# A change to a kernel

A Trainium2 kernel in raw Bass. Each change is traced through the code before it is run; then its result is given, and at the end why.

## The inputs

From the reference program:

~~~python
D_MODEL = 1024
BATCH = 1
SEQ = 2048
DEPTH = 1
CHUNK = 64
EPS = 1e-6
NEG = -1e30
A_HEADS = 8
A_KV_HEADS = 2
A_HEAD_DIM = 64
A_WINDOW = 128
A_WIN_CHUNKS = A_WINDOW // CHUNK
B_HEADS = 8
B_HEAD_DIM = 64
B_KV_RANK = 128
IDX_HEADS = 8
IDX_DIM = 64
TOPK_MAX = 256
Q_BLOCK = 128
REL_BUCKETS = 32
REL_MAX_DIST = 128
N_BIAS_HEADS = A_HEADS + B_HEADS
D_FF = ((-(-8 * D_MODEL // 3)) + 255) // 256 * 256
A_Q_W = A_HEADS * A_HEAD_DIM
A_KV_W = A_KV_HEADS * A_HEAD_DIM
B_Q_W = B_HEADS * B_HEAD_DIM
IDX_Q_W = IDX_HEADS * IDX_DIM
SPLITS = [A_Q_W, A_KV_W, A_KV_W, B_Q_W, B_KV_RANK, IDX_Q_W, IDX_DIM, IDX_HEADS, D_MODEL, D_MODEL]
D_IN = sum(SPLITS)
kernel_name = "hybrid_swa_sink_dsa_gated_trunk"
_drawn_inputs = setup_inputs
def setup_inputs(seed: int = 0) -> dict:
    key = jax.random.key(seed)
    ks = jax.random.split(key, 20)
    f32 = jnp.float32
    def nrm(k, shape, scale):
        return jax.random.normal(k, shape, f32) * scale
    def gain(k, shape):
        return 1.0 + 0.02 * jax.random.normal(k, shape, f32)
    return {
        "x": jax.random.normal(ks[0], (BATCH, SEQ, D_MODEL), f32),
        "norm1_g": gain(ks[1], (DEPTH, D_MODEL)),
        "w_in": nrm(ks[2], (DEPTH, D_MODEL, D_IN), D_MODEL ** -0.5),
        "rel_bias": nrm(ks[3], (REL_BUCKETS, N_BIAS_HEADS), 0.5),
        "sinks": nrm(ks[4], (DEPTH, A_HEADS), 0.5),
        "kv_norm_g": gain(ks[5], (DEPTH, B_KV_RANK)),
        "w_uk": nrm(ks[6], (DEPTH, B_KV_RANK, B_HEAD_DIM), B_KV_RANK ** -0.5),
        "w_uv": nrm(ks[7], (DEPTH, B_KV_RANK, B_HEAD_DIM), B_KV_RANK ** -0.5),
        "w_branch_a": nrm(ks[8], (DEPTH, A_Q_W, D_MODEL), A_Q_W ** -0.5),
        "w_branch_b": nrm(ks[9], (DEPTH, B_Q_W, D_MODEL), B_Q_W ** -0.5),
        "w_out": nrm(ks[10], (DEPTH, D_MODEL, D_MODEL), D_MODEL ** -0.5),
        "norm2_g": gain(ks[11], (DEPTH, D_MODEL)),
        "w_ffn_gate": nrm(ks[12], (DEPTH, D_MODEL, D_FF), D_MODEL ** -0.5),
        "w_ffn_up": nrm(ks[13], (DEPTH, D_MODEL, D_FF), D_MODEL ** -0.5),
        "w_ffn_down": nrm(ks[14], (DEPTH, D_FF, D_MODEL), D_FF ** -0.5),
        "norm_f_g": gain(ks[15], (D_MODEL,)),
    }
def setup_inputs(seed=0):
    import zlib
    import numpy as np
    out = dict(_drawn_inputs(seed))
    spreads = {}
    factors = {'norm1_g': 5.125, 'sinks': 8.0, 'kv_norm_g': 8.0, 'norm2_g': 3.851, 'norm_f_g': 2.862}
    for name, (base, spread) in spreads.items():
        noise = np.random.default_rng([zlib.crc32(name.encode()), seed]).standard_normal(out[name].shape)
        drawn = base * np.exp(spread * noise) if base else spread * noise
        out[name] = __import__('jax').numpy.asarray(drawn.astype(out[name].dtype))
    for name, factor in factors.items():
        out[name] = (out[name] * factor).astype(out[name].dtype)
    return out
~~~

## The kernel

This version passes the check below. Parts that the changes do not touch are left out, as marked.

~~~python
import numpy as np
import concourse.bass as bass
from concourse import mybir
from contextlib import ExitStack
P = 128
ROWS = 512
JT = ROWS // P
HEADS, HD = 8, 64
KVH = 2
NEG = -1e30
EPS = 1e-6
LOWEST = -3e38
# ... lines 13 to 16 left out
FTW = 384
# ... lines 18 to 20 left out
    def made(self, sem, key, by=1):
        self.now[sem.name] = self.now.get(sem.name, 0) + by
        self.seen[(sem.name, key)] = self.now[sem.name]
        return by
    def n(self, sem, key):
        return self.known.get((sem.name, key), 1)
def trunk_program(nc, io, known):
# ... lines 28 to 30 left out
    SEQ, D = x.shape[1], x.shape[2]
    DFF = io["w_ffn_gate"].shape[2]
    NB = SEQ // ROWS
    KT = D // P
    ET = HEADS * HD // P
    FT = DFF // P
    TOPK = min(256, SEQ // 4)
    TK = TOPK // P
    PARTS = [range(a, min(a + SLOTS, FT)) for a in range(0, FT, SLOTS)]
    C = Count(known)
    n, made = C.n, C.made
    w_in = io["w_in"][0]
    COL = dict(aq=0, ak=512, av=640, bq=768, lat=1280, iq=1408, ikw=1920, gate=1992)
    with ExitStack() as ctx:
        top = (nc.sbuf_base + 63) // 64 * 64
        place = [top]
        def at(name, shape, dt, offset):
            return nc.alloc_sbuf_tensor_at(name, shape, dt, offset=offset)
        def new(name, shape, dt):
            size = int(np.prod(shape[1:])) * (2 if dt == bf16 else 4)
            offset = place[0]
            place[0] += (size + 31) // 32 * 32
            return at(name, shape, dt, offset)
# ... lines 54 to 59 left out
        WRAW = [new(f"WRAW{i}", [P, SLOTS, P], f32) for i in range(2)]
        WHI = [new(f"WHI{i}", [P, SLOTS, P], f32r) for i in range(2)]
        WLO = [new(f"WLO{i}", [P, SLOTS, P], f32r) for i in range(2)]
        WUKhi, WUKlo = new("WUKhi", [P, P], f32r), new("WUKlo", [P, P], f32r)
        WUVhi, WUVlo = new("WUVhi", [P, HD], f32r), new("WUVlo", [P, HD], f32r)
# ... lines 65 to 72 stand in the diff
        MX, NM, SN = (new(s, [P, 4, 4], f32) for s in ("MX", "NM", "SN"))
        RS, ES, RR = new("RS", [P, 2, HEADS], f32), new("ES", [P, 2, HEADS], f32), new("RR", [P, 2, HEADS], f32)
        RV = new("RV", [P, ROWS], f32)
        rO, r1, rQ, rM, r3 = region(8192), region(32768), region(16384), region(16384), region(32768)
        rX, rK, rT = region(40960), region(16384), region(16384)
        assert place[0] <= nc.sbuf_usable_end, place[0] - nc.sbuf_usable_end
# ... lines 79 to 84 stand in the diff
        Q = at("Q", [P, HEADS, ROWS], f32r, rQ)
        RB = at("RB", [P, 2, LGW], f32, rM)
        LT, LSQ = at("LT", [P, ROWS], f32, rM + 8192), at("LSQ", [P, ROWS], f32, rM + 10240)
        LThi, LTlo = at("LThi", [P, ROWS], f32r, rM + 12288), at("LTlo", [P, ROWS], f32r, rM + 14336)
        HThi, HTlo = at("HThi", [P, KT, ROWS], f32r, r3), at("HTlo", [P, KT, ROWS], f32r, r3 + 16384)
# ... lines 90 to 93 left out
        MASK0 = at("MASK0", [P, JT, ROWS], bf16, rK)
# ... lines 95 to 100 left out
        FT16 = at("FT16", [HEADS, 2, FTW], f32, r1 + 4096)
# ... lines 102 to 116 left out
        OA = {k: at("OA" + k, [P, 4, HD], f32, r + 2048) for k, r in r_on.items()}
# ... lines 118 to 135 stand in the diff
        LP = [ctx.enter_context(nc.psum_tensor(f"LP{i}", [P, LGW], f32)) for i in range(2)]
        def sem(name):
            return ctx.enter_context(nc.semaphore(name))
        ident_in, const_in, ones_set = sem("ident_in"), sem("const_in"), sem("ones_set")
        ftab_ready, ftab_out, tab_in, taba_ready = (sem(s) for s in ("ftab_ready", "ftab_out", "tab_in", "taba_ready"))
        wu_hi, wu_ready = sem("wu_hi"), sem("wu_ready")
        w_in_sem = [sem(f"w_loaded{i}") for i in range(2)]
        w_hi, w_split = sem("w_hi"), sem("w_split")
        bank_full, logits_full, trans_full = sem("bank_full"), sem("logits_full"), sem("trans_full")
# ... lines 145 to 147 left out
        var_ready, std_ready, rinv_ready = sem("var_ready"), sem("std_ready"), sem("rinv_ready")
        h_ready, h_hi, h_split = sem("h_ready"), sem("h_hi"), sem("h_split")
        q_hi, q_ready = sem("q_hi"), sem("q_ready")
# ... lines 151 to 156 left out
        a_in, b_in, sc_in = sem("a_in"), sem("b_in"), sem("sc_in")
# ... lines 158 to 163 stand in the diff
        masked, negmax, probs, values_done = sem("masked"), sem("negmax"), sem("probs"), sem("values_done")
        pt_hi, pt_ready = sem("pt_hi"), sem("pt_ready")
        o_step, o_ready, ot_ready = sem("o_step"), sem("o_ready"), sem("ot_ready")
        oh_ready, os_ready = sem("oh_ready"), sem("os_ready")
        gated, merged, m_hi, m_split = sem("gated"), sem("merged"), sem("m_hi"), sem("m_split")
        silu_ready, ff_ready, ff_hi, ff_split = (sem(s) for s in ("silu_ready", "ff_ready", "ff_hi", "ff_split"))
        rows_added, rows_squared = sem("rows_added"), sem("rows_squared")
        rows_normed = [sem(f"rows_normed{i}") for i in range(2)]
# ... lines 172 to 175 left out
        def bank(key):
            return BANK[C.known.get(("bank use", key), 0) % 4]
# ... lines 178 to 189 left out
        def weights(w, rows, c0, width=P):
            return w[rows[0] * P:(rows[-1] + 1) * P, c0:c0 + width].rearrange("(k p) c -> p k c", p=P)
        def proj_jobs(b, kind, tiles, width=P):
# ... lines 193 to 199 left out
        def row_jobs(stage, b, w, part):
            return [(rows_job(stage, b, half, q, JT - 1), weights(w, part[2 * q:2 * q + 2], half * ROWS, ROWS))
                    for half in range(D // ROWS) for q in range(len(part) // 2)]
        def projections(b):
# ... lines 204 to 216 stand in the diff
            return jobs
        JOBS = [job for b in range(NB) for job in projections(b)] + [job for b in range(NB) for job in output_jobs(b)]
# ... lines 219 to 248 left out
        def searched(b):
            return [j for j in range(JT) if b * JT + j >= TK]
# ... lines 251 to 253 left out
        def width_of(b, j):
            return (b * JT + j + 1) * P
# ... lines 256 to 263 left out
        def found_at(b, j):
# ... lines 265 to 270 stand in the diff
        for b in range(NB):
# ... lines 272 to 278 left out
        def _(sp):
            def load_x(b):
# ... lines 281 to 286 stand in the diff
                sp.wait_ge(q_ready, n(q_ready, (b, kind, m, 1)))
# ... lines 288 to 346 left out
            def load_scores(b, j):
                w = width_of(b, j)
                made(sc_in, (b, j), 16)
                sp.dma_start(SCD[:, j, 0:w], io["scd"][b, j, :, 0:w]).then_inc(sc_in, 16)
# ... lines 351 to 356 left out
                    skew = bass.AP(io["ft"].tensor, s * HEADS * P * FTW + P - 1, [[FTW - 1, P], [P * FTW, HEADS], [1, BAND]])
# ... lines 358 to 385 left out
            for i, (key, src) in enumerate(JOBS):
# ... lines 387 to 408 stand in the diff
                    if key == ("fd", LAST, b, 1, 1):
                        sp.wait_ge(mask_ready, n(mask_ready, (b + 1, JT - 1)))
# ... lines 411 to 437 left out
        def _(pe):
# ... lines 439 to 441 left out
            def take(kind, sem_, key, use=None):
                given, ring = releases[kind], rings[kind]
                if len(given) >= len(ring):
                    pe.wait_ge(given[-len(ring)][0], n(*given[-len(ring)]))
                C.seen[(kind + " use", use)] = len(given)
                given.append((sem_, key))
                return ring[(len(given) - 1) % len(ring)]
# ... lines 449 to 451 left out
            def three(dst, whi, wlo, mhi, mlo, first, last):
# ... lines 453 to 459 stand in the diff
                k, width = src.shape[1], src.shape[2]
                dst = take("bank", *release, key)[0:width, :]
                pe.wait_ge(w_split, i + 1)
# ... lines 463 to 473 stand in the diff
                    for q in range(len(part) // 2):
# ... lines 475 to 514 left out
            todo, owed = [iter(())], [0]
# ... lines 516 to 533 stand in the diff
                for s, (kind, m) in enumerate(SECOND):
                    if kind == "gate":
                        release = (gate_ready, (b, m))
# ... lines 537 to 660 left out
            for b in range(NB):
# ... lines 662 to 668 left out
                attend(b, "b")
# ... lines 670 to 689 stand in the diff
            SCALE = HD ** -0.5
            def full(key):
                act.wait_ge(bank_full, n(bank_full, key))
# ... lines 693 to 715 left out
            act.dma_start(IDENT[:, :], io["ident"]).then_inc(ident_in, 16)
# ... lines 717 to 728 stand in the diff
                    if j:
# ... lines 730 to 810 left out
            def counts(b):
                if len(searched(b)) > 2:
                    yield
                for it in range(STEPS):
                    act.wait_ge(threshold_set, first_step[b] + it + 1)
                    for j in search_halves(b)[1]:
                        w = width_of(b, j)
                        nc.scalar.activation(mask_of(b)[:, j, 0:w], found_at(b, j)[:, 0:w], ACT.Sign,
# ... lines 819 to 833 stand in the diff
                for k in range(KT):
                    bk = full(("xt", b, k))
                    nc.scalar.activation(HThi[:, k, :], bk[:, :], ACT.Copy, scale=G1[:, k:k + 1]).then_inc(h_hi, made(h_hi, (b, 0, k)))
# ... lines 837 to 847 left out
                for s, (kind, m) in enumerate(SECOND):
# ... lines 849 to 867 left out
                    elif kind == "gate":
# ... lines 869 to 871 left out
                            act.wait_ge(gate_out[m % 2], 16 * g)
# ... lines 873 to 880 stand in the diff
                        act.wait_ge(lat_norm, n(lat_norm, b))
                        nc.scalar.copy(LThi[:, :], LT[:, :]).then_inc(lat_hi, made(lat_hi, b))
# ... lines 883 to 904 left out
            for b in range(NB):
# ... lines 906 to 922 left out
                for m in range(2):
                    for s in range(2):
# ... lines 925 to 931 stand in the diff
                act.wait_ge(bank_full, n(bank_full, ("br", b, KT - 1, 1)))
# ... lines 933 to 935 left out
                def square(stage, half, j):
                    act.wait_ge(rows_added, n(rows_added, (b, stage, half, j)))
                    if last_square[0] is not None:
                        act.wait_ge(rows_squared, n(rows_squared, last_square[0]))
                    last_square[0] = (b, stage, half, j)
# ... lines 941 to 963 stand in the diff
                                         ).then_inc(h_hi, made(h_hi, (b, 1, k)))
                for part in PARTS:
                    for i in part:
                        bk = full(("fg", b, i))
                        if i >= 2:
# ... lines 969 to 987 stand in the diff
            def full(key):
                dve.wait_ge(bank_full, n(bank_full, key))
# ... lines 990 to 1010 left out
            def q_heads(b, kind, m):
                bk = full((kind, b, m))
                dst = Q[:, 2 * m:2 * m + 2, :] if kind == "iq" else QS[QUERIES.index((kind, b, m)) % 2]
                for s in range(2):
# ... lines 1015 to 1017 left out
# ... lines 1018 to 1023 stand in the diff
                own, others = search_halves(b)
                col, own_col, others_col = slice(js[0], JT), slice(own[0], own[-1] + 1), slice(others[0], JT)
                junk = mask_of(b)
                def stepped(ins):
                    step[0] += 1
                    ins.then_inc(topk_step, 1)
                    return step[0]
                def done(ins):
                    dve.wait_ge(topk_step, stepped(ins))
                def count(some, threshold, op):
                    for j in some:
                        w = width_of(b, j)
                        last = stepped(nc.vector.tensor_scalar(junk[:, j, 0:w], found_at(b, j)[:, 0:w], threshold(j), None,
                                                               op, ALU.add, accum_out=CNT[:, j:j + 1]))
                    return last
# ... lines 1039 to 1051 left out
                for it in range(STEPS):
# ... lines 1053 to 1069 left out
                    dve.wait_ge(topk_step, at_take)
                    done(nc.vector.scalar_tensor_tensor(PREF[:, col], TAKE[:, col], bit[:, 0:1], PREF[:, col],
# ... lines 1072 to 1082 stand in the diff
                done(nc.vector.tensor_scalar(CARRY[:, col], LOW[:, col], 16, None, ALU.logical_shift_right))
                stepped(nc.vector.tensor_scalar(LOW[:, col], LOW[:, col], 65535, None, ALU.bitwise_and))
# ... lines 1085 to 1105 stand in the diff
            def attend(b, kind):
                items = units(b, kind)
                def masks(i, s):
# ... lines 1109 to 1127 left out
                    else:
                        if s:
# ... lines 1130 to 1136 stand in the diff
                        return
# ... lines 1138 to 1140 left out
                    if kind == "a":
                        nc.vector.tensor_scalar(NM[:, i % 4, :], MX[:, i % 4, :], -1.0, None, ALU.mult
                                                ).then_inc(o_step, made(o_step, ("nm", u)))
                        last = nc.vector.tensor_tensor(SN[:, i % 4, :], SINK[:, h0:h0 + 4], MX[:, i % 4, :], ALU.subtract)
# ... lines 1145 to 1211 left out
            def sums(b):
                for _, j, h, c, w in score_units(b):
# ... lines 1214 to 1226 left out
                    else:
                        dve.wait_ge(score_added, n(score_added, (b, j, h - 1, c)))
                        ins = nc.vector.scalar_tensor_tensor(s, r, iw, s, ALU.mult, ALU.add)
# ... lines 1230 to 1237 left out
            def project(b):
# ... lines 1239 to 1247 left out
                for s in range(2):
                    dve.wait_ge(k_hi, n(k_hi, (b, "ki", 1)))
                    nc.vector.tensor_tensor(KIlo[s * HD:(s + 1) * HD, rows], bk[0:HD, :], KIhi[0:HD, rows].bitcast(f32),
                                            ALU.subtract).then_inc(k_ready, made(k_ready, (b, "ki", s)))
                if b == 0:
                    for j in range(TK):
# ... lines 1254 to 1260 stand in the diff
                for s, (kind, m) in enumerate(SECOND):
# ... lines 1262 to 1321 left out
            for b in range(NB):
# ... lines 1323 to 1334 left out
                def look(phase, part=None):
                    for _ in range(search_slots(phase, part)):
# ... lines 1337 to 1354 stand in the diff
                        dve.wait_ge(xr_in[j], n(xr_in[j], b))
                    else:
                        dve.wait_ge(rows_added, n(rows_added, (b, before, half, j)))
# ... lines 1358 to 1381 stand in the diff
                                                    ).then_inc(rows_normed[0], made(rows_normed[0], (b, j - 1)))
# ... lines 1383 to 1387 left out
                before = ("wo",)
                for part in PARTS:
# ... lines 1390 to 1416 stand in the diff
                ending[0] = scaled_out(b)
# ... lines 1418 to 1433 left out
    half = P // 2
# ... lines 1435 to 1440 left out
def build(nc, shapes, known):
    f32 = mybir.dt.float32
    io = {name: nc.dram_tensor(f"in_{name}", shape, f32, kind="ExternalInput").ap() for name, shape in shapes.items()}
    io["out"] = nc.dram_tensor("out_0", shapes["x"], f32, kind="ExternalOutput").ap()
    io["ft"] = nc.dram_tensor("ft", (2 * HEADS, P, FTW), f32).ap()
# ... lines 1446 to 1466 left out
~~~

## The check

Each version is built for the chip and then run in the instruction-level simulator with its race detector on. The run must end, and the outputs must be finite and agree with the reference within bounds. A version can fail by a data race, a semaphore race, a deadlock, NaN or inf, wrong values, a read of memory that it has not written, or a refusal by the build. The simulator fills memory that was never written with NaN and refuses most reads of bytes that still belong to an earlier tile. The race detector takes semaphore waits and drains, with what follows from them, as order. Queue order serves between TensorE's matmuls and transposes, except in the row-tile case below; on another engine it does not order a compute instruction's write after an earlier compute instruction's read, whatever the distance. It also counts as data races, when nothing orders them, two engines on one PSUM bank and 32-partition quadrant, reads included; two matmuls from different row tiles of one tiling mode into one bank and quadrant; and two Pool instructions in which different Q7 cores both read or both write the same 16 partitions, the cores being counted from each operand's start partition. A wait on an engine's compute instruction covers its earlier compute instructions. Most reads of SBUF or PSUM bytes last written under another tensor's name are refused, padding included.

## Change 1, to the kernel above

~~~diff
--- before.py
+++ after.py
@@ -65,8 +65,9 @@
         G1, G2 = (new(s, [P, KT], f32) for s in ("G1", "G2"))
         GKV, SINK = new("GKV", [P, 1], f32), new("SINK", [P, HEADS], f32)
         IW = new("IW", [P, JT, HEADS], f32)
-        SS, SQA, SQB = (new(s, [P, JT], f32) for s in ("SS", "SQA", "SQB"))
-        CNT, NEED, SHIFT = (new(s, [P, JT], f32) for s in ("CNT", "NEED", "SHIFT"))
+        SS, SQA, SQB, SQC = (new(s, [P, JT], f32) for s in ("SS", "SQA", "SQB", "SQC"))
+        CNT, NEED = (new(s, [P, JT], f32) for s in ("CNT", "NEED"))
+        BIG, ROOT = new("BIG", [P, 1], f32), new("ROOT", [P, 1], f32)
         PREF, SIGN, THR, TAKE = (new(s, [P, JT], i32) for s in ("PREF", "SIGN", "THR", "TAKE"))
         BIT = [new(f"BIT{i}", [P, 1], i32) for i in range(2)]
         MORE, LOW, CARRY = (new(s, [P, JT], i32) for s in ("MORE", "LOW", "CARRY"))
@@ -79,6 +80,7 @@
         KIhi, KIlo = at("KIhi", [P, SEQ], f32r, rX), at("KIlo", [P, SEQ], f32r, rX + 8192)
         XN = at("XN", [P, JT, D], f32, rX + 16384)
         SC0 = at("SC0", [P, TK, ROWS], f32, rX + 32768)
+        EQ0 = at("EQ0", [P, TK, 2 * ROWS], bf16, rX + 32768)
         IWT = at("IWT", [HEADS, ROWS], f32, rX + 36864)
         CS0 = at("CS0", [P, ROWS], f32, rX + 38912)
         SCP = at("SCP", [P, JT, SEQ], f32, r1)
@@ -118,18 +120,19 @@
         OB = {k: at("OB" + k, [P, 4, HD], f32, r + 3072) for k, r in r_on.items()}
         OTB = at("OTB", [P, ET, ROWS], f32, r3)
         SCD = at("SCD", [P, JT, SEQ], f32, rX)
+        EQD = at("EQD", [P, JT, 2 * SEQ], bf16, rX)
         CSD = at("CSD", [P, SEQ], f32, rX + 32768)
         MASK = at("MASK", [P, JT, SEQ], bf16, rK)
         OThi = [at(f"OThi{i}", [P, ET, ROWS], f32r, r1 + 8192 * i) for i in range(2)]
         OTlo = [at(f"OTlo{i}", [P, ET, ROWS], f32r, r1 + 16384 + 8192 * i) for i in range(2)]
         XH = at("XH", [P, JT, D], f32, r1)
         X1 = at("X1", [P, JT, D], f32, r1 + 16384)
-        SL, FF = at("SL", [P, 2, ROWS], f32, r1), at("FF", [P, 2, ROWS], f32, r1 + 4096)
+        SL = at("SL", [P, 2, ROWS], f32, r1)
         SQJ = at("SQJ", [P, ROWS], bf16, rO)
         GFB = at("GFB", [P, D], f32, r3 + 12288)
         H2hi, H2lo = at("H2hi", [P, KT, ROWS], f32r, rQ), at("H2lo", [P, KT, ROWS], f32r, rM)
         GL = at("GL", [P, 2, 2, ROWS], f32, rM)
-        M1, M2 = at("M1", [P, 2, ROWS], f32, rM + 8192), at("M2", [P, 2, ROWS], f32, rM + 12288)
+        M1 = at("M1", [P, 2, ROWS], f32, rM + 8192)
         MGhi, MGlo = at("MGhi", [P, KT, ROWS], f32r, r3), at("MGlo", [P, KT, ROWS], f32r, r3 + 16384)
         FFhi, FFlo = at("FFhi", [P, SLOTS, ROWS], f32r, r3), at("FFlo", [P, SLOTS, ROWS], f32r, r3 + 16384)
         BANK = [ctx.enter_context(nc.psum_tensor(f"BANK{i}", [P, ROWS], f32)) for i in range(4)]
@@ -158,6 +161,7 @@
         relu_ready, score_added, score_ready = sem("relu_ready"), sem("score_added"), sem("score_ready")
         topk_step, dropped, mask_ready = sem("topk_step"), sem("dropped"), sem("mask_ready")
         threshold_set, tiles_counted = sem("threshold_set"), sem("tiles_counted")
+        found_ready, tile_signed, big_set, root_loaded = sem("found_ready"), sem("tile_signed"), sem("big_set"), sem("root_loaded")
         gate_ready = sem("gate_ready")
         gate_out = [sem(f"gate_out{i}") for i in range(2)]
         gate_in = [[sem(f"gate_in{i}{s}") for s in "ab"] for i in range(2)]
@@ -204,13 +208,12 @@
             jobs = proj_jobs(b, "iq", ET) + proj_jobs(b, "ikw", 1, HD + HEADS) + proj_jobs(b, "lat", 1)
             jobs += proj_jobs(b, "av", 1) + proj_jobs(b, "ak", 1) + proj_jobs(b, "aq", ET) + proj_jobs(b, "bq", ET)
             return jobs + proj_jobs(b, "gate", 2 * KT)
-        BRANCHES = [(0, 0)]
-        for m in range(KT):
-            BRANCHES += [(m + 1, 0)] * (m + 1 < KT) + [(m, 1)]
+        BRANCHES = [(m + i, s) for m in range(0, KT, 2) for s in range(2) for i in range(2)]
         def output_jobs(b):
             jobs = []
-            for m, s in BRANCHES:
-                jobs.append((("br", b, m, s), weights(io[("w_branch_a", "w_branch_b")[s]][0], range(ET), m * P)))
+            for m in range(0, KT, 2):
+                for s, w in enumerate(("w_branch_a", "w_branch_b")):
+                    jobs.append((("br", b, m + 1, s), weights(io[w][0], range(ET), m * P, 2 * P)))
             jobs += row_jobs(("wo",), b, io["w_out"][0], range(KT))
             for part in PARTS:
                 jobs += ffn_jobs(b, part)
@@ -265,6 +268,8 @@
             return SC0[:, j - searched(0)[0], :] if b == 0 else SCD[:, j, :]
         def mask_of(b):
             return MASK0 if b == 0 else MASK
+        def equal_at(b, j):
+            return EQ0[:, j - searched(0)[0], :] if b == 0 else EQD[:, j, :]
         STEPS = 31
         first_step = [0]
         first_count = [0]
@@ -281,6 +286,12 @@
                 for j in range(JT):
                     made(x_in[j], (b, 0), 16)
                     sp.dma_start(XN[:, j, :], x[0, b * ROWS + j * P:b * ROWS + (j + 1) * P, :]).then_inc(x_in[j], 16)
+            def write_table(i):
+                s, q = i // 4, slice(32 * (i % 4), 32 * (i % 4) + 32)
+                if i == 0:
+                    sp.wait_ge(ftab_ready, n(ftab_ready, 1))
+                sp.dma_start(io["ft"][s * HEADS:(s + 1) * HEADS, q], FT16[:, s:s + 1, :].to_broadcast([HEADS, 32, FTW])
+                             ).then_inc(ftab_out, 16)
             def spill_queries(key):
                 kind, b, m = key
                 r = QUERIES.index(key) % 2
@@ -387,22 +398,22 @@
                 k, width = src.shape[1], src.shape[2]
                 if LAG <= i < PROJ:
                     spill(JOBS[i - LAG][0])
+                if 10 <= i < 26 and i % 2:
+                    write_table((i - 10) // 2)
                 first_attention(i - PROJ + len(projections(NB - 1)))
                 if i >= 2:
                     sp.wait_ge(w_split, i - 1)
-                if width == ROWS:
-                    raw = WRAW[i % 2][:, :, :].rearrange("p (k s) c -> p k (s c)", k=2)
+                if width > P:
+                    raw = WRAW[i % 2][:, :, :].rearrange("p (k s) c -> p k (s c)", k=k)
                 else:
                     raw = WRAW[i % 2][:, 0:k, 0:width]
                 sp.dma_start(raw, src).then_inc(w_in_sem[i % 2], 16)
                 b = key[2] if key[0] == "fd" else key[1]
                 LAST = PARTS[-1][0]
                 if b + 1 < NB:
-                    if key in (("br", b, 2, 0), ("br", b, 4, 0), ("br", b, 6, 0)):
+                    if key[0] == "br" and key[3] and key[2] < KT:
                         sp.wait_ge(bank_full, n(bank_full, ("br", b, 0, 0)))
-                        load_scores(b + 1, key[2] // 2 - 1)
-                    if key == ("wo", b, 0, 0):
-                        load_scores(b + 1, JT - 1)
+                        load_scores(b + 1, key[2] // 2)
                     if key == ("fd", LAST, b, 0, 2):
                         sp.wait_ge(bank_full, n(bank_full, ("fu", b, FT - 1)))
                         load_queries(b + 1, "a")
@@ -453,7 +464,7 @@
                 nc.tensor.matmul(dst, whi, mhi, start=first, stop=False)
                 nc.tensor.matmul(dst, whi, mlo, start=False, stop=False)
                 return nc.tensor.matmul(dst, wlo, mhi, start=False, stop=last)
-            def job(mhi, mlo, release, ready=None, todo=None, owed=0):
+            def job(mhi, mlo, release, ready=None, todo=None, owed=0, beside=None):
                 i = job_no[0]
                 key, src = JOBS[i]
                 job_no[0] += 1
@@ -463,11 +474,27 @@
                 for s in range(k):
                     if ready is not None:
                         pe.wait_ge(ready[0], n(ready[0], (*ready[1], s)))
+                    if beside is not None:
+                        beside(s)
                     last = three(dst, WHI[i % 2][:, s, 0:width], WLO[i % 2][:, s, 0:width], mhi[:, s, :], mlo[:, s, :],
                                  s == 0, s == k - 1)
                     for _ in range(owed * (s + 1) // k - owed * s // k):
                         next(todo)
                 last.then_inc(bank_full, made(bank_full, key))
+            def branch(b, m, s):
+                i = job_no[0]
+                job_no[0] += 1
+                hi, lo = (w[i % 2][:, :, :].rearrange("p (k s) c -> p k (s c)", k=ET) for w in (WHI, WLO))
+                for c in range(2):
+                    dst = take("bank", *((m_split, (b, m + c)) if s else (gated, (b, m + c, s))), ("br", b, m + c, s))
+                    if c == 0:
+                        pe.wait_ge(w_split, i + 1)
+                    for e in range(ET):
+                        if m + c == 0:
+                            pe.wait_ge(os_ready, n(os_ready, (b, s, e)))
+                        last = three(dst[:, :], hi[:, e, c * P:(c + 1) * P], lo[:, e, c * P:(c + 1) * P], OThi[s][:, e, :],
+                                     OTlo[s][:, e, :], e == 0, e == ET - 1)
+                    last.then_inc(bank_full, made(bank_full, ("br", b, m + c, s)))
             def rows(stage, b, shi, slo, part, ready):
                 for half in range(D // ROWS):
                     dst = [take("bank" if half else "low", rows_added, (b, stage, half, j), (*stage, b, half, j)) for j in range(JT)]
@@ -516,18 +543,26 @@
             def project(b):
                 if b == 0:
                     pe.wait_ge(ident_in, 16)
-                for k in range(KT):
+                def turn(k):
                     dst = take("bank", h_split, (b, 0, k), ("xt", b, k))
                     for j in range(JT):
                         if k == 0:
                             pe.wait_ge(x_scaled, n(x_scaled, (b, j)))
                         last = nc.tensor.transpose(dst[:, j * P:(j + 1) * P], XN[:, j, k * P:(k + 1) * P], IDENT[:, :])
                     last.then_inc(bank_full, made(bank_full, ("xt", b, k)))
+                def turn_more(s):
+                    if 1 <= s < 5:
+                        turn(s + 3)
+                for k in range(4):
+                    turn(k)
                     if k < owed[0]:
                         next(todo[0])
                 owed[0] = 0
                 for m in range(ET):
-                    job(HThi, HTlo, (q_ready, (b, "iq", m, 1)), ready=(h_split, (b, 0)) if m == 0 else None)
+                    if m == 0:
+                        job(HThi, HTlo, (q_ready, (b, "iq", m, 1)), ready=(h_split, (b, 0)), beside=turn_more)
+                    else:
+                        job(HThi, HTlo, (q_ready, (b, "iq", m, 1)))
                 job(HThi, HTlo, (kw_ready, b))
                 job(HThi, HTlo, (sq_ready, (b, "kv", 0)))
                 todo[0] = score(b)
@@ -670,20 +705,29 @@
                 drained("values")
                 drained("trans")
                 drained("logits")
-                for m, s in BRANCHES:
-                    job(OThi[s], OTlo[s], (gated, (b, m, s)), ready=(os_ready, (b, s)) if m == 0 else None)
+                for m in range(0, KT, 2):
+                    for s in range(2):
+                        branch(b, m, s)
                 rows(("wo",), b, MGhi, MGlo, range(KT), m_split)
-                for j in range(JT):
-                    pe.wait_ge(rows_normed[j % 2], n(rows_normed[j % 2], (b, j)))
-                for k in range(KT):
+                def turn(k):
                     dst = take("low", h_split, (b, 1, k), ("x2t", b, k))
                     for j in range(JT):
+                        if k == 0:
+                            pe.wait_ge(rows_normed[j % 2], n(rows_normed[j % 2], (b, j)))
                         last = nc.tensor.transpose(dst[:, j * P:(j + 1) * P], XH[:, j, k * P:(k + 1) * P], IDENT[:, :])
                     last.then_inc(bank_full, made(bank_full, ("x2t", b, k)))
+                def turn_more(s):
+                    if s < 4:
+                        turn(s + 4)
+                for k in range(4):
+                    turn(k)
                 for part in PARTS:
                     for i in part:
-                        job(H2hi, H2lo, (silu_ready, (b, i)), ready=(h_split, (b, 1)) if i == 0 else None)
-                        job(H2hi, H2lo, (ff_ready, (b, i)))
+                        if i == 0:
+                            job(H2hi, H2lo, (silu_ready, (b, i)), ready=(h_split, (b, 1)), beside=turn_more)
+                        else:
+                            job(H2hi, H2lo, (silu_ready, (b, i)))
+                        job(H2hi, H2lo, (ff_split, (b, i)))
                     rows(("fd", part[0]), b, FFhi, FFlo, part, ff_split)
         @block.scalar
         def _(act):
@@ -717,12 +761,6 @@
             for i, (dst, src) in enumerate(consts):
                 made(const_in, i, 16)
                 act.dma_start(dst, src, allow_slow_non_contiguous=True).then_inc(const_in, 16)
-            def write_table(i):
-                s, q = i // 4, slice(32 * (i % 4), 32 * (i % 4) + 32)
-                if i == 0:
-                    act.wait_ge(ftab_ready, n(ftab_ready, 1))
-                act.dma_start(io["ft"][s * HEADS:(s + 1) * HEADS, q], FT16[:, s:s + 1, :].to_broadcast([HEADS, 32, FTW])
-                              ).then_inc(ftab_out, 16)
             def squared_rows(b, rows):
                 for j in rows:
                     act.wait_ge(x_in[j], n(x_in[j], (b, 0)))
@@ -819,15 +857,25 @@
                                              bias=THR[:, j:j + 1].bitcast(f32), accum_out=CNT[:, j:j + 1]
                                              ).then_inc(tiles_counted, 1)
                     yield
+                def signs(j):
+                    w = width_of(b, j)
+                    if j == searched(b)[0]:
+                        act.wait_ge(found_ready, n(found_ready, b))
+                    nc.scalar.activation(mask_of(b)[:, j, 0:w], found_at(b, j)[:, 0:w], ACT.Sign, bias=THR[:, j:j + 1].bitcast(f32),
+                                         scale=-1.0, accum_out=CNT[:, j:j + 1]).then_inc(tile_signed, made(tile_signed, (b, j)))
+                signs(searched(b)[0])
                 yield
                 for j in searched(b):
-                    yield
+                    if j + 1 < JT:
+                        signs(j + 1)
                     yield
                     w = width_of(b, j)
                     act.wait_ge(dropped, n(dropped, (b, j)))
-                    nc.scalar.mul(mask_of(b)[:, j, 0:w], found_at(b, j)[:, 0:w], NEG).then_inc(mask_ready, made(mask_ready, (b, j)))
+                    nc.scalar.activation(mask_of(b)[:, j, 0:w], equal_at(b, j)[:, 0:w], ACT.Relu, bias=BIG[:, 0:1], scale=NEG
+                                         ).then_inc(mask_ready, made(mask_ready, (b, j)))
                     yield
             pt_last = [None, None]
+            act.wait_ge(big_set, 1)
             early = counts(0)
             def project(b):
                 rows = slice(b * ROWS, (b + 1) * ROWS)
@@ -873,8 +921,6 @@
                         nc.scalar.activation(GS[:, m % 2, :], bk[:, :], ACT.Sigmoid).then_inc(gate_ready, made(gate_ready, (b, m)))
                         act.wait_ge(gate_ready, n(gate_ready, (b, m)))
                         act.dma_start(io["gates"][b, m], GS[:, m % 2, :]).then_inc(gate_out[m % 2], 16)
-                        if b == 0 and m % 2:
-                            write_table(m // 2)
                     else:
                         q_heads(b, kind, m)
                     if s == 2:
@@ -925,7 +971,7 @@
                         load_gate(m, s)
                 for m in range(KT):
                     act.wait_ge(merged, n(merged, (b, m)))
-                    nc.scalar.copy(MGhi[:, m, :], M1[:, m % 2, :]).then_inc(m_hi, made(m_hi, (b, m)))
+                    nc.scalar.copy(MGhi[:, m, :], bank(("br", b, m, 1))[:, :]).then_inc(m_hi, made(m_hi, (b, m)))
                     if m + 2 < KT:
                         load_gate(m + 2, 0)
                         load_gate(m + 2, 1)
@@ -941,23 +987,30 @@
                     nc.scalar.activation(SQJ[:, :], X1[:, j, half * ROWS:(half + 1) * ROWS], ACT.Square,
                                          accum_out=(SQB if half else SQA)[:, j:j + 1]
                                          ).then_inc(rows_squared, made(rows_squared, last_square[0]))
-                def root_row(j):
-                    act.wait_ge(var_ready, n(var_ready, (b, 1, j)))
-                    nc.scalar.activation(SS[:, j:j + 1], SS[:, j:j + 1], ACT.Sqrt).then_inc(std_ready, made(std_ready, (b, 1, j)))
-                    if j % 2:
-                        act.wait_ge(rinv_ready, n(rinv_ready, (b, 1, j)))
-                        nc.scalar.activation(XH[:, j, :], X1[:, j, :], ACT.Copy, scale=SS[:, j:j + 1]
-                                             ).then_inc(rows_normed[1], made(rows_normed[1], (b, j)))
+                def root_row(stage, which, j):
+                    act.wait_ge(rows_squared, n(rows_squared, (b, stage, 1, j)))
+                    nc.scalar.activation(SS[:, j:j + 1], SQB[:, j:j + 1], ACT.Sqrt, bias=SQC[:, j:j + 1], scale=1.0 / D
+                                         ).then_inc(std_ready, made(std_ready, (b, which, j)))
+                def load_root(which):
+                    act.wait_ge(var_ready, n(var_ready, (b, which)))
+                    if b or which > 1:
+                        act.wait_ge(root_loaded, n(root_loaded, (b, 1) if which > 1 else (b - 1, 2)))
+                    nc.scalar.activation(ROOT[:, :], SQC[:, 0:1], ACT.Sqrt).then_inc(root_loaded, made(root_loaded, (b, which)))
+                def scale_row(j):
+                    act.wait_ge(rinv_ready, n(rinv_ready, (b, 1, j)))
+                    nc.scalar.activation(XH[:, j, :], X1[:, j, :], ACT.Copy, scale=SS[:, j:j + 1]
+                                         ).then_inc(rows_normed[1], made(rows_normed[1], (b, j)))
                 last_square = [None]
                 look("wo")
                 for j in range(JT):
                     square(("wo",), 0, j)
                 look("wo")
-                for j in range(JT + 1):
-                    if j < JT:
-                        square(("wo",), 1, j)
-                    if j:
-                        root_row(j - 1)
+                load_root(1)
+                for j in range(JT):
+                    square(("wo",), 1, j)
+                    root_row(("wo",), 1, j)
+                    if j >= 2:
+                        scale_row(j) if j % 2 else scale_row(j - 1)
                 for k in range(KT):
                     act.wait_ge(bank_full, n(bank_full, ("x2t", b, k)))
                     nc.scalar.activation(H2hi[:, k, :], low_bank(("x2t", b, k))[:, :], ACT.Copy, scale=G2[:, k:k + 1]
@@ -969,19 +1022,21 @@
                             act.wait_ge(ff_ready, n(ff_ready, (b, i - 2)))
                         nc.scalar.activation(SL[:, i % 2, :], bk[:, :], ACT.Silu).then_inc(silu_ready, made(silu_ready, (b, i)))
                         act.wait_ge(ff_ready, n(ff_ready, (b, i)))
-                        nc.scalar.copy(FFhi[:, i - part[0], :], FF[:, i % 2, :]).then_inc(ff_hi, made(ff_hi, (b, i)))
+                        nc.scalar.copy(FFhi[:, i - part[0], :], bank(("fu", b, i))[:, :]).then_inc(ff_hi, made(ff_hi, (b, i)))
                         look("ff", part)
                     look("fd", part)
                     if part is PARTS[-1]:
                         for half in range(D // ROWS):
+                            if half:
+                                load_root(2)
                             for j in range(JT):
                                 square(("fd", part[0]), half, j)
+                                if half:
+                                    root_row(("fd", part[0]), 2, j)
                     else:
                         look("fd", part)
                 for _ in found:
                     pass
-                act.wait_ge(var_ready, n(var_ready, (b, 2)))
-                nc.scalar.activation(SS[:, :], SS[:, :], ACT.Sqrt).then_inc(std_ready, made(std_ready, (b, 2)))
         @block.vector
         def _(dve):
             SCALE = HD ** -0.5
@@ -1018,6 +1073,7 @@
                     nc.vector.scalar_tensor_tensor(dst[o, s, :], bk[r, :], SCALE, dst[r, s, :].bitcast(f32),
                                                    ALU.mult, ALU.subtract).then_inc(q_ready, made(q_ready, (b, kind, m, s)))
             nc.vector.memset(ONES[:, :], 1.0).then_inc(ones_set, 1)
+            nc.vector.memset(BIG[:, :], -NEG).then_inc(big_set, 1)
             step = [0]
             def search(b):
                 js = searched(b)
@@ -1072,11 +1128,9 @@
                                                         ALU.bitwise_and, ALU.bitwise_or))
                 done(nc.vector.tensor_scalar(SIGN[:, others_col], SIGN[:, others_col], -2 ** 31, None, ALU.bitwise_xor))
                 done(nc.vector.tensor_tensor(THR[:, col], PREF[:, col], SIGN[:, col], ALU.bitwise_xor))
-                dve.wait_ge(topk_step, count(js, lambda j: THR[:, j:j + 1].bitcast(f32), ALU.is_gt))
-                yield
-                stepped(nc.vector.tensor_scalar(MORE[:, col], CNT[:, col], float(TOPK), None, ALU.is_ge))
-                stepped(nc.vector.tensor_scalar(SHIFT[:, col], CNT[:, col], float(TOPK), None, ALU.is_ge))
-                stepped(nc.vector.tensor_scalar(NEED[:, col], CNT[:, col], -1.0, float(TOPK), ALU.mult, ALU.add))
+                dve.wait_ge(topk_step, count(others, lambda j: THR[:, j:j + 1].bitcast(f32), ALU.is_gt))
+                stepped(nc.vector.memset(MORE[:, own_col], 0))
+                stepped(nc.vector.tensor_scalar(MORE[:, others_col], CNT[:, others_col], float(TOPK), None, ALU.is_ge))
                 stepped(nc.vector.tensor_scalar(LOW[:, col], PREF[:, col], 65535, None, ALU.bitwise_and))
                 done(nc.vector.tensor_scalar(PREF[:, col], PREF[:, col], 16, None, ALU.logical_shift_right))
                 done(nc.vector.tensor_tensor(LOW[:, col], LOW[:, col], MORE[:, col], ALU.add))
@@ -1085,21 +1139,21 @@
                 done(nc.vector.tensor_tensor(PREF[:, col], PREF[:, col], CARRY[:, col], ALU.add))
                 done(nc.vector.tensor_scalar(PREF[:, col], PREF[:, col], 16, None, ALU.logical_shift_left))
                 done(nc.vector.tensor_tensor(PREF[:, col], PREF[:, col], LOW[:, col], ALU.bitwise_or))
-                done(nc.vector.tensor_tensor(THR[:, col], PREF[:, col], SIGN[:, col], ALU.bitwise_xor))
+                nc.vector.tensor_tensor(THR[:, col], PREF[:, col], SIGN[:, col], ALU.bitwise_xor
+                                        ).then_inc(found_ready, made(found_ready, b))
+                yield
                 cum = CS0 if b == 0 else CSD
                 for j in js:
                     w = width_of(b, j)
-                    thr = THR[:, j:j + 1].bitcast(f32)
-                    s, e, c = found_at(b, j)[:, 0:w], junk[:, j, 0:w], cum[:, 0:w]
-                    done(nc.vector.tensor_scalar(e, s, thr, None, ALU.is_equal))
-                    yield
+                    sign, e, c = junk[:, j, 0:w], equal_at(b, j)[:, 0:w], cum[:, 0:w]
+                    dve.wait_ge(tile_signed, n(tile_signed, (b, j)))
+                    stepped(nc.vector.tensor_scalar(NEED[:, j:j + 1], CNT[:, j:j + 1], 0.5, float(TOPK - w / 2), ALU.mult, ALU.add))
+                    done(nc.vector.tensor_scalar(e, sign, 0.0, None, ALU.is_equal))
                     done(nc.vector.tensor_tensor_scan(c, e, e, 0.0, ALU.add, ALU.max))
                     yield
-                    if j in others:
-                        done(nc.vector.scalar_tensor_tensor(NEED[:, j:j + 1], cum[:, w - 1:w], SHIFT[:, j:j + 1],
-                                                            NEED[:, j:j + 1], ALU.mult, ALU.add))
-                    done(nc.vector.scalar_tensor_tensor(e, c, NEED[:, j:j + 1], e, ALU.is_le, ALU.mult))
-                    nc.vector.scalar_tensor_tensor(s, s, thr, e, ALU.is_le, ALU.subtract
+                    done(nc.vector.scalar_tensor_tensor(NEED[:, j:j + 1], cum[:, w - 1:w], 0.5, NEED[:, j:j + 1],
+                                                        ALU.mult, ALU.add))
+                    nc.vector.scalar_tensor_tensor(e, c, NEED[:, j:j + 1], sign, ALU.is_le, ALU.subtract
                                                    ).then_inc(dropped, made(dropped, (b, j)))
                     yield
                     dve.wait_ge(dropped, n(dropped, (b, j)))
@@ -1130,7 +1184,7 @@
                             dve.wait_ge(masked, n(masked, (u, 0)))
                         last = nc.vector.tensor_tensor_reduce(
                             LG[kind][i % 4][:, c:c + cw], src[:, 0:cw], mask_of(b)[:, j, c:c + cw], 1.0,
-                            MX[:, i % 4, 0:1] if s else LOWEST, ALU.add, ALU.max, MX[:, i % 4, s:s + 1])
+                            MX[:, i % 4, 0:1] if s else LOWEST, ALU.subtract, ALU.max, MX[:, i % 4, s:s + 1])
                     last.then_inc(masked, made(masked, (u, c)))
                 def maxima(i):
                     if i >= len(items):
@@ -1254,7 +1308,7 @@
                         w = width_of(0, j)
                         nc.vector.memset(MASK0[:, j, 0:w], 0.0).then_inc(topk_step, 1)
                         dve.wait_ge(topk_step, step[0] + 1)
-                        nc.vector.memset(MASK0[0:HD, j, w - HD:w], NEG).then_inc(topk_step, 1)
+                        nc.vector.memset(MASK0[0:HD, j, w - HD:w], -NEG).then_inc(topk_step, 1)
                         step[0] += 2
                         dve.wait_ge(topk_step, step[0])
                 todo = sums(b)
@@ -1337,18 +1391,19 @@
                         next(found, None)
                 for m, s in BRANCHES:
                     dve.wait_ge(gate_in[m % 2][s], n(gate_in[m % 2][s], (b, m)))
-                    if s == 0 and m >= 2:
-                        dve.wait_ge(m_split, n(m_split, (b, m - 2)))
                     bk = full(("br", b, m, s))
-                    nc.vector.tensor_tensor((M1, M2)[s][:, m % 2, :], bk[:, :], GL[:, m % 2, s, :], ALU.mult
-                                            ).then_inc(gated, made(gated, (b, m, s)))
-                    if s:
-                        dve.wait_ge(gated, n(gated, (b, m, 1)))
-                        nc.vector.tensor_tensor(M1[:, m % 2, :], M1[:, m % 2, :], M2[:, m % 2, :], ALU.add
-                                                ).then_inc(merged, made(merged, (b, m)))
-                        dve.wait_ge(m_hi, n(m_hi, (b, m)))
-                        nc.vector.tensor_tensor(MGlo[:, m, :], M1[:, m % 2, :], MGhi[:, m, :].bitcast(f32), ALU.subtract
-                                                ).then_inc(m_split, made(m_split, (b, m)))
+                    if s == 0:
+                        if m >= 2:
+                            dve.wait_ge(merged, n(merged, (b, m - 2)))
+                        nc.vector.tensor_tensor(M1[:, m % 2, :], bk[:, :], GL[:, m % 2, s, :], ALU.mult
+                                                ).then_inc(gated, made(gated, (b, m, s)))
+                        continue
+                    nc.vector.tensor_tensor(bk[:, :], bk[:, :], GL[:, m % 2, s, :], ALU.mult).then_inc(gated, made(gated, (b, m, s)))
+                    dve.wait_ge(gated, n(gated, (b, m, s)))
+                    nc.vector.tensor_tensor(bk[:, :], bk[:, :], M1[:, m % 2, :], ALU.add).then_inc(merged, made(merged, (b, m)))
+                    dve.wait_ge(m_hi, n(m_hi, (b, m)))
+                    nc.vector.tensor_tensor(MGlo[:, m, :], bk[:, :], MGhi[:, m, :].bitcast(f32), ALU.subtract
+                                            ).then_inc(m_split, made(m_split, (b, m)))
                 def add_row(stage, before, half, q, j):
                     dve.wait_ge(bank_full, n(bank_full, rows_job(stage, b, half, q, j)))
                     if before is None:
@@ -1358,24 +1413,23 @@
                     c = X1[:, j, half * ROWS:(half + 1) * ROWS]
                     nc.vector.tensor_tensor(c, rows_bank(stage, b, half, j)[:, :], c, ALU.add
                                             ).then_inc(rows_added, made(rows_added, (b, stage, half, j)))
-                def mean_square(cols, stage, which):
-                    dve.wait_ge(rows_squared, n(rows_squared, (b, stage, 1, cols.stop - 1)))
-                    nc.vector.tensor_tensor(SS[:, cols], SQA[:, cols], SQB[:, cols], ALU.add
-                                            ).then_inc(rinv_ready, made(rinv_ready, (*which, "sum")))
-                    dve.wait_ge(rinv_ready, n(rinv_ready, (*which, "sum")))
-                    nc.vector.tensor_scalar(SS[:, cols], SS[:, cols], 1.0 / D, EPS, ALU.mult, ALU.add
-                                            ).then_inc(var_ready, made(var_ready, which))
-                    dve.wait_ge(std_ready, n(std_ready, which))
-                    nc.vector.reciprocal(SS[:, cols], SS[:, cols]).then_inc(rinv_ready, made(rinv_ready, which))
+                def half_mean(stage, which):
+                    dve.wait_ge(rows_squared, n(rows_squared, (b, stage, 0, JT - 1)))
+                    nc.vector.tensor_scalar(SQC[:, :], SQA[:, :], 1.0 / D, EPS, ALU.mult, ALU.add
+                                            ).then_inc(var_ready, made(var_ready, (b, which)))
+                def inverse(which, j):
+                    dve.wait_ge(std_ready, n(std_ready, (b, which, j)))
+                    nc.vector.reciprocal(SS[:, j:j + 1], SS[:, j:j + 1]).then_inc(rinv_ready, made(rinv_ready, (b, which, j)))
                 look("wo")
                 for j in range(JT):
                     add_row(("wo",), None, 0, KT // 2 - 1, j)
                 look("wo")
+                half_mean(("wo",), 1)
                 for j in range(JT + 1):
                     if j < JT:
                         add_row(("wo",), None, 1, KT // 2 - 1, j)
                     if j:
-                        mean_square(slice(j - 1, j), ("wo",), (b, 1, j - 1))
+                        inverse(1, j - 1)
                         if j % 2:
                             dve.wait_ge(rinv_ready, n(rinv_ready, (b, 1, j - 1)))
                             nc.vector.tensor_scalar(XH[:, j - 1, :], X1[:, j - 1, :], SS[:, j - 1:j], None, ALU.mult
@@ -1390,27 +1444,28 @@
                     for i in part:
                         bk = full(("fu", b, i))
                         dve.wait_ge(silu_ready, n(silu_ready, (b, i)))
-                        if i >= 2:
-                            dve.wait_ge(ff_split, n(ff_split, (b, i - 2)))
-                        nc.vector.tensor_tensor(FF[:, i % 2, :], bk[:, :], SL[:, i % 2, :], ALU.mult
+                        nc.vector.tensor_tensor(bk[:, :], bk[:, :], SL[:, i % 2, :], ALU.mult
                                                 ).then_inc(ff_ready, made(ff_ready, (b, i)))
                         dve.wait_ge(ff_hi, n(ff_hi, (b, i)))
-                        nc.vector.tensor_tensor(FFlo[:, i - part[0], :], FF[:, i % 2, :], FFhi[:, i - part[0], :].bitcast(f32),
+                        nc.vector.tensor_tensor(FFlo[:, i - part[0], :], bk[:, :], FFhi[:, i - part[0], :].bitcast(f32),
                                                 ALU.subtract).then_inc(ff_split, made(ff_split, (b, i)))
                         look("ff", part)
                     for half in range(D // ROWS):
                         if half == 0 or part is not PARTS[-1]:
                             look("fd", part)
+                        if half and part is PARTS[-1]:
+                            half_mean(("fd", part[0]), 2)
                         for j in range(JT):
                             add_row(("fd", part[0]), before, half, len(part) // 2 - 1, j)
                     before = ("fd", part[0])
                 for _ in found:
                     pass
-                mean_square(slice(0, JT), before, (b, 2))
+                for j in range(JT):
+                    inverse(2, j)
                 def scaled_out(b):
                     dve.wait_ge(gf_in, n(gf_in, b))
-                    dve.wait_ge(rinv_ready, n(rinv_ready, (b, 2)))
                     for j in range(JT):
+                        dve.wait_ge(rinv_ready, n(rinv_ready, (b, 2, j)))
                         nc.vector.scalar_tensor_tensor(X1[:, j, :], X1[:, j, :], SS[:, j:j + 1], GFB[:, :], ALU.mult, ALU.mult
                                                        ).then_inc(y_ready, made(y_ready, (b, j)))
                         yield
~~~

### Trace

1. The hunks, in order.
   - Allocations: SHIFT goes; SQC, BIG and ROOT arrive. EQ0 and EQD (bf16) alias SC0 and SCD. FF and M2 go.
   - Semaphores found_ready, tile_signed, big_set and root_loaded are added.
   - Branch jobs become pairs 256 columns wide, and BRANCHES is reordered.
   - `write_table` moves from ACT to SP. The weight view uses `k=k`, and `load_scores` fires on other keys.
   - PE: `job` gains `beside`, `branch` is new, and the `xt` and `x2t` transposes are split into four early and four inside a job. The `fu` release becomes ff_split.
   - ACT: signs with accumulated counts, mask by Relu, MGhi and FFhi copied from PSUM, roots taken per row.
   - DVE: the search tail, mask subtracted, products in place in PSUM, reciprocals per row.

2. Allocations. An EQD row is 2*2048*2 = 8192 bytes, as an SCD row is 2048*4. An EQ0 row is 1024*2 = 2048 bytes, as an SC0 row is 512*4. New `new` space is a few 32-byte pads (SQC, BIG, ROOT less SHIFT), so growth is small.

3. Is the mask right? `sign` is Sign(THR - s): -1 above, 0 equal, +1 below. CNT = less - greater, so TOPK - greater = TOPK - w/2 + CNT/2 + equal/2. The code forms exactly that in two steps. `e = (c <= NEED) - sign` gives 1 or 2 above, 1 or 0 at equality, 0 or -1 below. Relu(NEG*e + 1e30) gives 0 for kept entries and 1e30 or 2e30 for dropped ones, and `ALU.subtract` applies it. MASK0 is set to `-NEG`, in agreement. The values hold.

4. Does writing EQ overtake a read of the scores? DVE waits `tile_signed` for (b, j) before writing `equal_at(b, j)`. DVE's own counts were waited through topk_step. ACT reads EQ after `dropped`. The alias is ordered, and the bytes read are written under the EQ name.

5. Branch weights. `src` is [128, 4, 256]; SLOTS = 8 gives "p (k s) c" with k=4, s=2, so [128, 4, 256]. PE uses the same view. The lines that split WRAW into WHI and WLO are left out, so their handling of width 256 is not shown.

6. Branch order. BRANCHES is (0,0), (1,0), (0,1), (1,1), (2,0) and so on, as `branch` issues it. (2,0) takes the bank of (0,0) after `gated`; (2,1) takes that of (0,1) after `m_split`. DVE waits `m_hi` before its last read, so ACT's read of the bank is covered as well. M1 for m=2 waits `merged` for m=0. The gates for m=2 are issued after `m_hi` for m=0, which DVE reaches before (2,0). No cycle.

7. Score loads. Keys with s=1 have m+1 = 1, 3, 5, 7, so `key[2] // 2` is 0, 1, 2, 3. Each wait on `("br", b, 0, 0)` needs only the first output job, whose weights were issued earlier. It can be met.

8. FFN. `fu` is multiplied in place (one PSUM input, one SBUF input, fp32 out, which the Trainium skill's PSUM page allows to VectorE), ACT copies after ff_ready, DVE subtracts after ff_hi, and the bank is freed by ff_split. The accesses to the bank are serial.

9. The `x2t` split: does the low ring block? `turn(0..3)` take four. In job `fg` 0, step s waits `h_split` (b,1,s) and then calls `turn(s + 4)`. The job's own output comes from "bank", not from "low". If the low ring has four entries, `turn(s+4)` reuses the one of transpose s, already released. The ring definition is left out, but this pattern fits.

10. The `xt` split is different: it takes from "bank", and so does the job around it. `bank(key)` returns `BANK[... % 4]` and BANK has `range(4)`, so that ring has four entries. Projection of b=0, positions in `given`:
    - `for k in range(4): turn(k)` takes positions 0, 1, 2, 3 (banks 0 to 3), released by h_split (0,0,k).
    - `job(..., (q_ready, (b, "iq", m, 1)), ..., beside=turn_more)` with m=0 runs `dst = take("bank", *release, key)` before its s loop. That is position 4, bank 0, after h_split (0,0,0). Its release is q_ready (0,"iq",0,1).
    - s=0: `turn_more(0)` does nothing.
    - s=1: `turn(4)`, position 5, bank 1, waits on position 1, h_split k=1. Met.
    - s=2: `turn(5)`, position 6, bank 2, waits on h_split k=2. Met.
    - s=3: `turn(6)`, position 7, bank 3, waits on h_split k=3. Met.
    - s=4: `if 1 <= s < 5` still admits it, so `turn(7)` takes position 8, bank 0. `given` holds 8 entries and `given[-4]` is position 4, the running job's own.

11. Can that last wait be met? PE would emit `pe.wait_ge(q_ready, n(q_ready, (0, "iq", 0, 1)))`. DVE produces this in `q_heads`, which starts with `bk = full((kind, b, m))`, a wait on bank_full of ("iq", 0, 0). That increment is `last.then_inc(bank_full, made(bank_full, key))`, placed after the whole s loop, k = 8 trips. The wait sits in the PE stream ahead of the matmuls of s=4 to 7. PE therefore waits for DVE, and DVE waits for a later PE instruction. q_ready starts at zero and no earlier query job raises it, so this first block cannot pass by an old count.

12. Could another order of takes rescue it? The ring position comes from the order in which the code calls `take`, and the job's take precedes every `beside` call. The ready wait at s=4 needs h_split k=4 from `turn(4)`, already issued, so PE does arrive at the fatal wait. There it stops.

13. Remaining places. `root_row` reads SQB and SQC after rows_squared and load_root's var_ready wait. BIG is set before ACT's `big_set` wait. `write_table` on SP runs at odd i from 11 to 25, tables 0 to 7. All these are met no earlier than, or independently of, the stall.

14. Weighing. Width 256 in the unseen split lines stays only a possibility. The bank cycle of steps 10 and 11 is certain on every schedule, in the first projection job. The forecast is a hang of PE on q_ready, with DVE on bank_full.

Verdict before the run: it deadlocks (chance of passing: 3 in 100).

### Result

The version deadlocked.

~~~text
DeadlockException: Deadlock detected!
simulate(): machine quiescent with 51 timeline(s) still parked — deadlock:
  core 0 I-1380: parked on SemWait { wait: SyncWait { sync_type: semaphore, id: 113, ant_name: Some("bank_full"), wait_mode: sem_ge_imm, wait_value: Some(11), wait_reg: None }, receive_overhead_ns: 35 }
  core 0 I-195: parked on SemWait { wait: SyncWait { sync_type: semaphore, id: 112, ant_name: Some("w_split"), wait_mode: sem_ge_imm, wait_value: Some(3), wait_reg: None }, receive_overhead_ns: 0 }
  core 0 I-23802: parked on SemWait { wait: SyncWait { sync_type: semaphore, id: 113, ant_name: Some("bank_full"), wait_mode: sem_ge_imm, wait_value: Some(10), wait_reg: None }, receive_overhead_ns: 8 }
[cut]
~~~

## Trying a fix

Steps 10 and 11 found it: likely ACT parks on `bank_full` 10, `("xt", 0, 7)`, and the weight split on 11, `("iq", 0, 0)`, holding SP at `w_split` 3. The list is cut before PE. At most three takes may follow the job's own; a fifth early transpose supplies that.

~~~diff
--- before.py
+++ after.py
@@ -552,7 +552,7 @@
                     last.then_inc(bank_full, made(bank_full, ("xt", b, k)))
                 def turn_more(s):
-                    if 1 <= s < 5:
-                        turn(s + 3)
-                for k in range(4):
+                    if 1 <= s < 4:
+                        turn(s + 4)
+                for k in range(5):
                     turn(k)
                     if k < owed[0]:
~~~

Transposes 0 to 4 now precede the job's take, and 5 to 7 wait on `h_split` of 2, 3 and 4, all issued earlier. The next job waits on the first one's `q_ready` after its last matmul, so the cycle is gone. The loop still draws owed score units in step with `k`, but five at most; an unseen larger count, the unseen split of 256-wide weights, or the search tail could hold a second fault. These weigh less than the closed cycle. Chance of passing: 82 in 100.

The patched version passed the check.

The run confirms that the cycle is gone and that the owed draws, the 256-wide split and the search tail hold under this check; the patched version was not run on a chip. The patch cures the fault. It leaves three transposes beside the job instead of four. Reading 10 as `("xt", 0, 7)` and 11 as `("iq", 0, 0)` guessed at left-out lines. The `x2t` split takes from "low" and needs no mending.

## Why change 1 failed

The rule comes from `take` and from `BANK`, which has `range(4)`: a take waits for the release four takes back. Before the change all eight `xt` transposes were taken ahead of the first `iq` job, so each could wait only on an earlier release. The Trainium skill's page on debugging hangs lists unsatisfiable semaphore waits as a cause of hangs, so a chip would hang too; not run.

The trace in hindsight. The forecast was right; steps 10 and 11 decided it. The closing words of step 14, "with DVE on bank_full", are not shown: the DVE lines that raise `h_split` are left out, and the message names no engine. Steps 5, 9 and 10 rest partly on left-out lines: the weight split, the low ring and the `rings` table. The positions and bank numbers of step 10 also assume that nothing takes a bank earlier in the left-out lines; an earlier take would shift them all, but the distance of four takes, which decides, would stay. The patched version keeps the wide branch jobs and the `x2t` split, and its pass settles those doubts under this check.

To carry over. When takes from a ring are moved inside a job that holds a slot of the same ring, count the takes between the job's own take and its last matmul: with four slots, the fourth waits on the job itself.
